# A change to a kernel

A Trainium2 kernel in raw Bass. Each change is traced through the code before it is run; then its result is given, and at the end why.

## The inputs

From the reference program:

~~~python
D_MODEL = 1024
BATCH = 1
SEQ = 512
DEPTH = 1
CHUNK = 64
D_RNN = 1024
RNN_BLOCKS = 16
RNN_BLOCK_DIM = D_RNN // RNN_BLOCKS
CONV_WIDTH = 4
LRU_C = 8.0
N_HEADS = 16
N_KV_HEADS = 4
HEAD_DIM = 64
D_ATTN = N_HEADS * HEAD_DIM
D_KV = N_KV_HEADS * HEAD_DIM
IDX_HEADS = 8
IDX_DIM = 64
TOPK_MAX = 256
D_FF = 4 * D_MODEL
N_BRANCHES = 2
EPS = 1e-6
SPLITS = (D_RNN, D_RNN, D_ATTN, D_KV, D_KV, IDX_HEADS * IDX_DIM, IDX_DIM, IDX_HEADS, N_BRANCHES * D_MODEL)
D_IN = D_RNN + D_RNN + D_ATTN + D_KV + D_KV + IDX_HEADS * IDX_DIM + IDX_DIM + IDX_HEADS + N_BRANCHES * D_MODEL
MEM_LEN = 256
GLA_HEADS = 4
GLA_DK = 64
GLA_DV = 128
GLA_RANK = 16
GLA_TAU = 16.0
GLA_CHUNK = 64
SWA_HEADS = 8
SWA_KV_HEADS = 2
SWA_DH = 64
WINDOW = 128
REL_BUCKETS = 32
REL_MAX_DIST = 128
CROSS_HEADS = 4
CROSS_DH = D_MODEL // CROSS_HEADS
D_FF_2 = 2816
CONV_WIDTH_2 = 3
GLA_KW = GLA_HEADS * GLA_DK
GLA_VW = GLA_HEADS * GLA_DV
SWA_QW = SWA_HEADS * SWA_DH
SWA_KVW = SWA_KV_HEADS * SWA_DH
def setup_inputs(seed=0):
    out = dict(first_inputs(seed))
    for name, value in second_inputs(seed + 1).items():
        if name != "x":
            out[name + "_2"] = value
    return out
def setup_inputs(seed=0):
    import zlib
    import numpy as np
    out = dict(_drawn_inputs(seed))
    spreads = {}
    factors = {'norm1_w': 3.591,
     'rg_ba': 8.0,
     'rg_bx': 8.0,
     'q_norm_w': 8.0,
     'k_norm_w': 8.0,
     'idx_k_norm_w': 6.307,
     'gate_b': 8.0,
     'norm2_w': 2.814,
     'norm_mix_2': 4.761,
     'b_alpha_2': 3.636,
     'gla_gain_2': 8.0,
     'sinks_2': 45.048,
     'norm_cross_2': 8.0,
     'norm_mem_2': 8.0,
     'norm_ffn_2': 15.76,
     'conv_b_2': 32.405,
     'norm_final_2': 8.076}
    for name, (base, spread) in spreads.items():
        noise = np.random.default_rng([zlib.crc32(name.encode()), seed]).standard_normal(out[name].shape)
        drawn = base * np.exp(spread * noise) if base else spread * noise
        out[name] = __import__('jax').numpy.asarray(drawn.astype(out[name].dtype))
    for name, factor in factors.items():
        out[name] = (out[name] * factor).astype(out[name].dtype)
    return out
~~~

## The kernel

This version passes the check below. Parts that the changes do not touch are left out, as marked.

~~~python
from contextlib import ExitStack
import numpy as np
import concourse.bass as bass
from concourse import mybir
F32 = mybir.dt.float32
F32R = mybir.dt.float32r
BF16 = mybir.dt.bfloat16
I32 = mybir.dt.int32
ALU = mybir.AluOpType
ACT = mybir.ActivationFunctionType
AX = mybir.AxisListType.X
ds = bass.ds
P = 128
T = 512
D = 1024
KT = D // P
# ... lines 17 to 19 left out
SLOTS = 4
# ... lines 21 to 25 left out
J_RNN = 17
# ... lines 27 to 41 left out
NVEC = 0
for _name, _n in (("norm1", 8), ("conv_w", 32), ("conv_b", 8), ("ba", 8), ("bx", 8), ("lam", 8), ("qn", 1),
                  ("kn", 1), ("ikn", 1), ("gate_b", 16), ("norm2", 8), ("mix", 8), ("b_alpha", 2), ("gla", 1),
                  ("sinks", 8), ("cross", 8), ("mem", 8), ("ffn", 8), ("conv_w2", 132), ("conv_b2", 44),
                  ("final", 8)):
    VEC[_name] = NVEC
    NVEC += _n
# ... lines 49 to 54 stand in the diff
GELU_B = 0.044715
class Steps:
    def __init__(self, eng, sem):
        self.eng, self.sem, self.n, self.more = eng, sem, 0, 0
    def did(self, ins):
        ins.then_inc(self.sem, 1)
        self.n += 1
    def wait(self):
        self.eng.wait_ge(self.sem, self.more + self.n)
    def enter(self, i, per):
        self.more = self.more + i * per
        return self.n
    def leave(self, began, count, per, more):
        assert self.n - began == per, (self.n - began, per)
        self.n, self.more = began + per * count, more
def heads_of_tile(t):
    return (t, 4 + t) if t < 4 else (4 + t, 8 + t)
def build(nc, w_all, x_t, mem_t, vecs, consts, sel_c, rg_w, consts2, row_table, out):
    with ExitStack() as ctx:
        def sb(name, shape, dt=F32):
            return ctx.enter_context(nc.sbuf_tensor(name, shape, dt))
        def sem(name):
            return ctx.enter_context(nc.semaphore(name))
# ... lines 78 to 80 left out
        a_hi = sb("a_hi", [P, KT, T], F32R)
        a_lo = sb("a_lo", [P, KT, T], F32R)
        b_hi = sb("b_hi", [P, KT, T], F32R)
        b_lo = sb("b_lo", [P, KT, T], F32R)
        vec = sb("vec", [P, NVEC])
        cst = sb("cst", [P, 4 * P + 4])
        ident = cst[:, 0:P]
        unseen = cst[:, P:P + 64]
        masked = cst[:, P + 64:2 * P]
        halves = cst[:, 2 * P:2 * P + 2]
        ones2 = cst[:, 2 * P + 2:2 * P + 4]
# ... lines 92 to 98 stand in the diff
        acc = sb("acc", [P, T])
        row = acc
        rstd = sb("rstd", [P, T])
        arena = sb("arena", [P, 38, T])
        x = arena[:, 30:38, :]
        def tiles(i, n=1):
            return arena[:, i:i + n, :]
# ... lines 106 to 109 left out
        kz = tiles(20, 4)
        vz = tiles(24, 4).rearrange("p g (t c) -> p g t c", c=P)
# ... lines 112 to 120 left out
        gate = arena[:, 19, :]
        sg1 = tiles(20, 8)
        act_t = tiles(0, 2)
        act_s = tiles(2, 2)
        PAD = 8
        rx = [flat(tiles(32, 2))[:, 0:PAD + T], flat(tiles(34, 2))[:, 0:PAD + T]]
        rg = [arena[:, 0, :], arena[:, 1, :]]
        rc = [arena[:, 2, :], arena[:, 3, :]]
# ... lines 129 to 135 stand in the diff
        w_alpha = c2[:, 0:256]
        rel_rows = c2[:, 256:384]
        bucket = c2[:, 384:768]
        g_qd = tiles(19, 4)
        g_ki = tiles(23, 2)
        g_ke = tiles(25, 2).rearrange("p a b -> p (a b)").rearrange("p (t c) -> p t c", c=256)
        g_bc = tiles(27, 2)
        g_e = arena[:, 29, :]
        g_vt = [arena[:, i, :].rearrange("p (t c) -> p t c", c=P) for i in (27, 28, 29, 0)]
# ... lines 145 to 168 left out
        job_ps = [ctx.enter_context(nc.psum_tensor(f"job{i}", [P, T], F32)) for i in range(2)]
        s_ps = [ctx.enter_context(nc.psum_tensor(f"score{i}", [P, T], F32)) for i in range(3)]
        t_ps = [ctx.enter_context(nc.psum_tensor(f"turn{i}", [P, T], F32)) for i in range(2)]
        o_ps = ctx.enter_context(nc.psum_tensor("o", [P, T], F32))
        sums = o_ps[:, 0:P].rearrange("p (t c) -> p t c", c=32)
        raw_landed = [sem(f"raw_landed{i}") for i in range(SLOTS)]
        x_landed = [sem(f"x_landed{i}") for i in range(4)]
        SEMS = {}
        def s(name):
            if name not in SEMS:
                SEMS[name] = sem(name)
            return SEMS[name]
        def vcol(name, i=0, n=1):
            if isinstance(i, int):
                return vec[:, VEC[name] + i:VEC[name] + i + n]
            return vec[:, ds(i + VEC[name], n)]
        def at(t, i):
            return t[:, i, :] if isinstance(i, int) else flat(t[:, ds(i, 1), :])
        block = ctx.enter_context(nc.Block())
        stop = build.stop
        splits = {17: 22, J_END: J_END}.get(stop, stop + 3)
# ... lines 190 to 195 stand in the diff
                    sp.wait_ge(s("lo_ready"), i * SLOTS + (sl + 1 - SLOTS))
                    sp.dma_start(raw[:, sl], w_all[ds(i * SLOTS + sl, 1)].rearrange("a p c -> p (a c)")).then_inc(
                        raw_landed[sl], 16)
# ... lines 199 to 206 stand in the diff
                    nc.gpsimd.tensor_tensor(w_lo[:, sl], raw[:, sl], w_hi[:, sl].bitcast(F32),
                                            ALU.subtract).then_inc(s("lo_ready"), 1)
            with pool.Fori(0, splits // SLOTS) as i:
                rest(i, SLOTS)
            rest(splits // SLOTS, splits % SLOTS)
# ... lines 212 to 225 left out
        def _(pe):
            mm, tp = nc.tensor.matmul, nc.tensor.transpose
            def block_of(k, kts, hi, lo, n=T, last=7):
                sl, ps = k % SLOTS, job_ps[k % 2]
# ... lines 230 to 235 left out
            def open_job(k, m=0):
                pe.wait_ge(s("lo_ready"), 4 * m + (k + 1))
                if not (isinstance(m, int) and k + 4 * m < 2):
                    pe.wait_ge(s("job_taken"), 4 * m + (k - 1))
            def job(k, hi, lo, m=0, n=T, last=7, tiles_ready=None):
                open_job(k, m)
                if tiles_ready is None:
                    block_of(k, range(last + 1), hi, lo, n, last).then_inc(s("job_done"), 1)
                    return
                counts, base = tiles_ready
                for kt in range(last + 1):
                    pe.wait_ge(counts, base + kt + 1)
                    ins = block_of(k, [kt], hi, lo, n, last)
                ins.then_inc(s("job_done"), 1)
            def sum_stat(src, col, rhs):
                for t in range(QT):
                    ins = mm(sums[:, t, col:col + 2], src[:, t * P:t * P + P], rhs, start=True, stop=True)
                return ins
            def turn_stat(c):
                pe.wait_ge(s("st_inv"), c + 1)
                for t in range(QT):
# ... lines 257 to 263 stand in the diff
            def norm_spread(c):
# ... lines 265 to 272 stand in the diff
            job(J_IQ + 1, a_hi, a_lo)
            pe.wait_ge(s("qk_sq"), 1)
            sum_stat(sq[:, 0], 0, halves).then_inc(s("st_sum"), 1)
            job(J_IQ + 2, a_hi, a_lo)
            turn_stat(1)
            for t in range(QT):
                ins = tp(t_ps[1][:, t * P:t * P + P], p1[:, 0, t * P:t * P + P], ident)
# ... lines 280 to 282 left out
            spread(0, t_ps[0][:]).then_inc(s("qk_spread"), 1)
# ... lines 284 to 287 left out
            pe.wait_ge(s("job_taken"), 5)
# ... lines 289 to 294 left out
            job(J_V, a_hi, a_lo)
            job(J_V + 1, a_hi, a_lo)
            pe.wait_ge(s("qk_sq"), 2)
            sum_stat(sq[:, 1], 0, halves).then_inc(s("qk_sum"), 1)
            with pe.Fori(0, 2) as i:
                for k in range(4):
                    job(J_Q + k, a_hi, a_lo, m=i)
                    pe.wait_ge(s("qk_sq"), 4 * i + (k + 3))
                    for t in range(QT):
# ... lines 304 to 311 stand in the diff
                for t in range(QT):
# ... lines 313 to 324 stand in the diff
                for c in range(2):
                    ins = mm(s_ps[c][:], rgw[:, u, c * P:c * P + P], rc[u], start=True, stop=True)
                ins.then_inc(s("rnn_mm"), 1)
            def rnn_body(i, ahead):
                job(J_RNN + 2, a_hi, a_lo, m=i)
                job(J_RNN + 3, a_hi, a_lo, m=i)
                rnn_gates(0, i)
                if ahead:
                    job(J_RNN + 4, a_hi, a_lo, m=i)
# ... lines 334 to 342 left out
            def head(kvt, i, hh):
                u, half = hh // 2, hh % 2
                n, m0 = kvt * 8 + hh, i * 4
                k, m = J_MIX + n, i
                hi, lo = (a_hi, a_lo) if half == 0 else (b_hi, b_lo)
                def scores(qt, ps):
                    w = P * (qt + 1)
                    mm(ps[:, 0:w], identb[:], keep[:, qt, 0:w], start=True, stop=False)
                    mm(ps[:, 0:w], q_now[:, u, qt * P:qt * P + P], kz[:, 2 * kvt + half, 0:w],
                       start=False, stop=True).then_inc(s("att_mm"), 1)
                if half == 0:
                    pe.wait_ge(s("q_copied"), i * 2 + (kvt * 4 + u + 1))
# ... lines 355 to 360 stand in the diff
                scores(2, s_ps[2])
                block_of(k, range(3, 6), hi, lo)
                pe.wait_ge(s("att_prob"), m0 * 4 + (4 * n + 1))
                for kt in range(4):
                    ins = tp(t_ps[0][:, kt * P:kt * P + P], prob[:, 3, kt * P:kt * P + P], ident)
                ins.then_inc(s("att_turn"), 1)
                pe.wait_ge(s("att_prob"), m0 * 4 + (4 * n + 3))
                tp(t_ps[1][:, 0:P], prob[:, 0, 0:P], ident)
                for kt in range(2):
                    ins = tp(t_ps[1][:, P + kt * P:2 * P + kt * P], prob[:, 1, kt * P:kt * P + P], ident)
# ... lines 371 to 377 left out
                block_of(k, range(7, 8), hi, lo).then_inc(s("job_done"), 1)
# ... lines 379 to 416 left out
            if stop > 137:
# ... lines 418 to 426 left out
                pe.wait_ge(s("job_taken"), J_IN2 + 13)
                mm(s_ps[2][:, 0:384], rel_rows, bucket, start=True, stop=True).then_inc(s("rel_mm"), 1)
# ... lines 429 to 460 left out
                for h in range(4):
                    ps = (o_ps, s_ps[1])[h % 2]
# ... lines 463 to 473 left out
                for h in range(4):
# ... lines 475 to 478 left out
                    ins.then_inc(s("st_sum") if h == 3 else s("go_sum"), 1)
# ... lines 480 to 546 left out
            if stop > 172:
# ... lines 548 to 551 left out
                ins.then_inc(s("st_sum"), 1)
# ... lines 553 to 559 left out
                pe.wait_ge(s("job_taken"), J_OC)
# ... lines 561 to 619 left out
        def _(act):
            fn = nc.scalar.activation
            def split(k, m=0):
                sl = k % SLOTS
                act.wait_ge(raw_landed[sl], 16 * m + 16 * (k // SLOTS + 1))
                if not (isinstance(m, int) and k + 4 * m < SLOTS):
                    act.wait_ge(s("job_done"), 4 * m + (k - 3))
                fn(w_hi[:, sl], raw[:, sl], ACT.Copy).then_inc(s("hi_ready"), 1)
            def root(c):
                act.wait_ge(s("st_ms"), c + 1)
                fn(stat_cols(c), stat_cols(c), ACT.Sqrt).then_inc(s("st_root"), 1)
            def rows(c):
                act.wait_ge(s("st_turn"), c + 1)
                fn(row[:], s_ps[2][:], ACT.Copy).then_inc(s("st_row"), 1)
            def take_rstd(n, dst=None, w=T):
                act.wait_ge(s("norm_spread"), n)
                fn(rstd[:] if dst is None else dst, t_ps[0][:, 0:w], ACT.Copy).then_inc(s("rstd_ready"), 1)
            def square_tile(n, f, src):
                if 8 * n + f >= 2:
                    act.wait_ge(s("acc_done"), max(8 * n + f - 1, 1))
                fn(sq[:, f % 2, :], src, ACT.Square).then_inc(s("sq_ready"), 1)
            def prep(n, f, name, hi):
                square_tile(n, f, x[:, f, :])
                fn(hi[:, f, :], x[:, f, :], ACT.Copy, scale=vcol(name, f)).then_inc(s("xhi_ready"), 1)
            def load_x():
# ... lines 645 to 655 stand in the diff
            act.wait_ge(s("lam_step"), 2)
# ... lines 657 to 666 stand in the diff
            take_rstd(1)
            split(5)
            act.wait_ge(s("job_taken"), 1)
            act.wait_ge(s("acc_done"), 8)
            fn(sq[:, 0, :], p1[:, 0, :], ACT.Square).then_inc(s("qk_sq"), 1)
            split(6)
            root(1)
            rows(1)
            act.wait_ge(s("iw_turned"), 1)
            fn(iw, t_ps[1][:].rearrange("p (t c) -> p t c", c=P)[:, :, 64:72], ACT.Copy,
               scale=float((64 ** -0.5) * (8 ** -0.5))).then_inc(s("iw_ready"), 1)
# ... lines 678 to 682 left out
            for n in range(24):
# ... lines 684 to 687 left out
                fn(rel[:, n % 2, 0:P * (t + 1)], s_ps[n % 3][:, 0:P * (t + 1)], ACT.Relu).then_inc(s("idx_relu"), 1)
                if n == 12:
                    act.wait_ge(s("job_taken"), J_K + 1)
                    fn(sq[:, 1, :], p1[:, J_K, :], ACT.Square).then_inc(s("qk_sq"), 1)
            split(10)
            act.wait_ge(s("job_taken"), J_K + 2)
            fn(sq[:, 0, :], p1[:, J_K + 1, :], ACT.Square).then_inc(s("qk_sq"), 1)
            split(11)
            with act.Fori(0, 2) as i:
                for c in range(4):
                    split(J_Q + 3 + c, i)
# ... lines 699 to 712 stand in the diff
                def conv_head(u, i):
                    act.wait_ge(s("job_taken"), i * 4 + (J_RNN + 2 * u + 1))
                    f = i * 2 + u
                    fn(rc[u], rx[u][:, PAD:PAD + T], ACT.Identity, scale=vcol("conv_w", f + 24),
                       bias=vcol("conv_b", f)).then_inc(s("conv_head"), 1)
                def gelu_square(u, i):
                    act.wait_ge(s("job_taken"), i * 4 + (J_RNN + 2 * u + 2))
                    fn(sq[:, u, :], rg[u], ACT.Square).then_inc(s("gelu_sq"), 1)
                def rnn_decay(u, i):
                    f, n = i * 2 + u, i * 2 + (u + 1)
                    act.wait_ge(s("rnn_mm"), n)
                    fn(rr[u], s_ps[0][:], ACT.Tanh, scale=0.5, bias=half_ba_at(f)).then_inc(s("act_step"), 1)
                    fn(ri[u], s_ps[1][:], ACT.Tanh, scale=0.5, bias=half_bx_at(f)).then_inc(s("rnn_tanh"), 1)
                    act.wait_ge(s("rnn_tanh"), n)
                    fn(ra[u], rr[u], ACT.Exp, scale=half_lam_at(f), bias=half_lam_at(f)).then_inc(s("act_step"), 1)
                    fn(rr[u], rr[u], ACT.Tanh, scale=neg_half_lam_at(f), bias=neg_half_lam_at(f)).then_inc(
# ... lines 729 to 739 left out
                def rnn_pair(i, ahead):
                    act.dma_start(rgw, rg_w[ds(i * 2, 2)].rearrange("f p c -> p f c")).then_inc(
                        s("rgw_landed"), 16)
                    conv_head(0, i)
                    gelu_square(0, i)
                    split(J_RNN + 5, i)
                    conv_head(1, i)
                    split(J_RNN + 6, i)
                    gelu_square(1, i)
                    rnn_decay(0, i)
                    if ahead:
                        split(J_RNN + 7, i)
                    rnn_decay(1, i)
                    for u in range(2):
                        act.wait_ge(s("gelu_p"), i * 2 + (u + 1))
                        fn(sq[:, u, :], sq[:, u, :], ACT.Tanh).then_inc(s("gelu_tanh"), 1)
                    if ahead:
                        split(J_RNN + 8, i)
                    for u in range(2):
                        act.wait_ge(s("rnn_m"), i * 2 + (u + 1))
# ... lines 760 to 772 stand in the diff
                        for u in range(2):
                            fn(q_now[:, u, :], at(q_raw, i * 2 + (kvt * 4 + u)), ACT.Copy).then_inc(s("q_copied"), 1)
                        for hh in range(4):
                            n, half, f = kvt * 8 + hh, hh % 2, i * 2 + (kvt * 4 + hh // 2)
                            split(J_MIX + n + 3, i)
                            for e, qt in enumerate((3, 1, 0, 2)):
                                w = P * (qt + 1)
                                ps = (s_ps[2], s_ps[1], s_ps[2], s_ps[0])[qt]
                                act.wait_ge(s("att_max"), i * 16 + (4 * n + e + 1))
                                fn(prob[:, qt, 0:w], ps[:, 0:w], ACT.Exp, bias=nmax[:, qt:qt + 1],
                                   accum_out=rsum[:, qt:qt + 1]).then_inc(s("att_exp"), 1)
                            for e, qt in enumerate((3, 2)):
# ... lines 785 to 787 left out
                                fn(prob_t[:, 0:qt + 1, qt * P:qt * P + P],
                                   t_ps[0][:, 0:P * (qt + 1)].rearrange("p (k c) -> p k c", c=P),
                                   ACT.Copy).then_inc(s("turn_act"), 1)
                            if half == 0:
                                act.wait_ge(s("job_taken"), i * 4 + (J_MIX + n + 1))
                                act.wait_ge(s("params_ready"), 1)
                                fn(gate, gate, ACT.Tanh, scale=0.5, bias=scol(48, f)).then_inc(s("gate_ready"), 1)
                            else:
                                act.wait_ge(s("att_pv"), i * 4 + (n + 2))
                                fn(at(arena, f + Y_ATT), o_ps[:], ACT.Copy).then_inc(s("att_out"), 1)
            if stop > 49:
# ... lines 799 to 801 left out
                with act.Fori(0, 2) as i:
                    for c in range(4):
                        split(J_G1 + 3 + c, i)
                        fn(at(b_hi, i * 4 + c), at(y_att, i * 4 + c), ACT.Copy).then_inc(s("yhi_ready"), 1)
                        act.wait_ge(s("job_taken"), i * 4 + (J_G1 + c + 1))
                        fn(at(sg1, i * 4 + c), at(sg1, i * 4 + c), ACT.Tanh, scale=0.5,
                           bias=scol(56, i * 4 + c)).then_inc(s("sg_ready"), 1)
                with act.Fori(0, 2) as i:
                    for c in range(4):
                        split(J_OA + 3 + c, i)
                        act.wait_ge(s("mix_ready"), i * 4 + (c + 1))
                        fn(at(a_hi, i * 4 + c), at(mix, i * 4 + c), ACT.Copy, scale=0.5).then_inc(s("mhi_ready"), 1)
                for f in range(8):
                    split(J_OUT + 3 + f)
                    act.wait_ge(s("job_taken"), J_OUT + f + 1)
                    prep(1, f, "norm2", b_hi)
            if stop > 73:
                def ff_hidden(c, g, i):
                    n = g * 8 + i * 4 + (c + 1)
                    act.wait_ge(s("job_taken"), g * 16 + i * 4 + (J_FF + c + 1))
                    fn(act_s[:, c % 2, :], act_t[:, c % 2, :], ACT.Square).then_inc(s("ff_sq"), 1)
                    fn(at(a_hi, i * 4 + c), act_t[:, c % 2, :], ACT.Square).then_inc(s("fhi_ready"), 1)
# ... lines 824 to 848 left out
                for f in range(8):
                    split(J_FF + 59 + f)
                    act.wait_ge(s("job_taken"), J_FF + 57 + f)
                    prep(2, f, "mix", b_hi)
            if stop > 137:
# ... lines 854 to 863 left out
                fn(row_sb[:, 0:384], s_ps[2][:, 0:384], ACT.Copy).then_inc(s("rel_row"), 1)
                act.wait_ge(s("rel_row"), 1)
                act.dma_start(row_table, row_sb[0:8, 0:384]).then_inc(s("row_stored"), 16)
                for c in range(2):
                    act.wait_ge(s("z_min"), c + 1)
                    fn(sq[:, c, :], s_ps[c][:], ACT.Abs, bias=vcol("b_alpha", c)).then_inc(s("gla_ln"), 1)
                act.wait_ge(s("gla_ln"), 2)
                for c in range(2):
                    fn(sq[:, c, :], sq[:, c, :], ACT.Exp, scale=-1.0).then_inc(s("gla_ln"), 1)
                act.wait_ge(s("gla_ln"), 4)
                for c in range(2):
                    fn(sq[:, c, :], sq[:, c, :], ACT.Ln, bias=1.0).then_inc(s("gla_ln"), 1)
                act.wait_ge(s("row_stored"), 16)
                for c in range(2):
# ... lines 878 to 880 left out
                    else:
                        act.wait_ge(s("g_end_ready"), 1)
                        fn(g_dec, g_end, ACT.Exp, scale=1 / 16).then_inc(s("gla_dec"), 1)
                    fn(g_e, g_bc[:, c, :], ACT.Exp, scale=1 / 16).then_inc(s("gla_exp"), 1)
                    fn(sq[:, 0, :], g_bc[:, c, :], ACT.Exp, scale=-1 / 16).then_inc(s("gla_exp"), 1)
                    act.wait_ge(s("gla_left"), c + 1)
                    fn(sq[:, 1, :], sq[:, 1, :], ACT.Exp, scale=1 / 16).then_inc(s("gla_exp"), 1)
                act.wait_ge(s("gk_end"), 2)
                for h in range(4):
                    act.wait_ge(s("gv_turned"), h + 1)
                    fn(g_vt[h], t_ps[h % 2][:].rearrange("p (t c) -> p t c", c=P), ACT.Copy).then_inc(
# ... lines 892 to 910 left out
            if stop > 156:
# ... lines 912 to 959 left out
                for f in range(8):
# ... lines 961 to 965 left out
                    fn(a_hi[:, f, 0:MEM], memx[:, f, :], ACT.Copy, scale=vcol("mem", f)).then_inc(s("memhi"), 1)
            if stop > 172:
# ... lines 968 to 977 left out
                for c in range(4):
                    act.wait_ge(s("cv_turned"), c + 1)
                    fn(c_v[:, :, 2 * c * P:(2 * c + 2) * P], t_ps[c % 2][:].rearrange("p (e c) -> p e c", c=2 * P),
                       ACT.Copy).then_inc(s("cv_ready"), 1)
# ... lines 982 to 989 left out
                for c in range(4):
                    for e in range(2):
                        act.wait_ge(s("cr_turn"), 2 * c + e + 1)
                        fn(c_pt[c % 2][:, e, :], t_ps[e][:], ACT.Copy).then_inc(s("cr_pt"), 1)
                    if c < 3:
                        cross_exp(c + 1)
                    for k in range(2):
                        act.wait_ge(s("cr_pv"), 2 * c + k + 1)
                        fn(a_hi[:, 2 * c + k, :], job_ps[k][:], ACT.Copy).then_inc(s("chi_ready"), 1)
                for f in range(8):
                    split(J_OC + 3 + f)
                    act.wait_ge(s("job_taken"), J_OC + f + 1)
                    prep(4, f, "ffn", b_hi)
            if stop > 196:
                def ff2_pair(p, job0, i, f, m):
                    for u in range(2):
                        act.wait_ge(s("job_taken"), i * 4 + (job0 + u + 1))
                        col = i * 2 + (22 * u + p)
                        fn(f_c[u], f_u[u][:, PAD:PAD + T], ACT.Identity, scale=vcol("conv_w2", col + 88),
                           bias=vcol("conv_b2", col)).then_inc(s("f_head"), 1)
# ... lines 1010 to 1012 left out
                    fn(at(a_hi, i * 2 + f), f_h, ACT.Copy).then_inc(s("hhi_ready"), 1)
                k, done = J_FF2, 0
                for gi, g in enumerate(FF2_GROUPS):
# ... lines 1016 to 1035 left out
                    else:
                        for f in range(8):
                            if k + 3 + f < J_END:
                                split(k + 3 + f)
                            act.wait_ge(s("job_taken"), k + f + 1)
# ... lines 1041 to 1050 left out
        def _(dve):
            v = nc.vector
            st = Steps(dve, s("dve_step"))
            did, settle = st.did, st.wait
            def stt(out_, a, sc, b, op0=ALU.mult, op1=ALU.mult):
                return v.scalar_tensor_tensor(out=out_, in0=a, scalar=sc, in1=b, op0=op0, op1=op1)
            def tt(out_, a, b, op):
                return v.tensor_tensor(out_, a, b, op)
# ... lines 1059 to 1064 left out
            def take(k, dst, m=0, w=T, by=None):
                done(k, m)
                tt(dst, job_ps[k % 2][:, 0:w], rstd[:] if by is None else by, ALU.mult).then_inc(s("job_taken"), 1)
            def inverse(c, parts):
                dve.wait_ge(s("st_sum"), c + 1)
# ... lines 1070 to 1078 left out
            def add_square(n, f):
                dve.wait_ge(s("sq_ready"), 8 * n + f + 1)
                if f == 0:
                    v.tensor_copy(acc[:], sq[:, 0, :]).then_inc(s("acc_done"), 1)
                else:
                    dve.wait_ge(s("acc_done"), 8 * n + f)
# ... lines 1085 to 1094 stand in the diff
            settle()
            did(tt(small[:, 8:16], small[:, 8:16], small[:, 0:8], ALU.add))
            settle()
            did(ts(half_lam, small[:, 8:16], -4.0))
            did(ts(neg_half_lam, small[:, 8:16], 4.0))
# ... lines 1100 to 1108 stand in the diff
            take(J_IK, p1[:, 0, :])
            take(J_IQ, p1[:, 1, :])
            take(J_IQ + 1, p1[:, 2, :])
            inverse(1, [(rbuf[:, :, 0:2], sums[:, :, 0:2], 1.0 / 64, EPS)])
            take(J_IQ + 2, p1[:, 3, :])
            dve.wait_ge(s("qk_spread"), 1)
            dve.wait_ge(s("job_taken"), 1)
            settle()
            stt(ikz[0:64, 0, :], p1[0:64, 0, :], vcol("ikn")[0:64], t_ps[0][0:64, :]).then_inc(s("ik_normed"), 1)
# ... lines 1118 to 1136 left out
            for c in range(8):
# ... lines 1138 to 1145 left out
                take(J_Q + c, p1[:, J_Q + c, :])
            settle()
            did(v.memset(keep[:, 0, 0:64], 0.0))
            did(v.tensor_copy(keep[:, 0, 64:P], masked))
            for t in (1, 2, 3):
                w = P * (t + 1)
                ins = ts(keep[:, t, 0:w], score[:, t - 1, 0:w], (UNSEEN + TAKEN) / 2, MASKED, ALU.is_gt, ALU.mult)
                if t < 3:
                    did(ins)
# ... lines 1155 to 1164 stand in the diff
                        ps[64:128, :]).then_inc(s("qk_normed"), 1)
                else:
                    q = p1[:, J_Q + n - 2, :]
                    stt(q, q, vcol("qn"), ps[:]).then_inc(s("qk_normed"), 1)
            if stop > 17:
                def conv_tail(u, i):
                    for j in range(3):
                        dve.wait_ge(s("conv_head"), i * 2 + (u + 1)) if j == 0 else settle()
                        ins = stt(rc[u], rx[u][:, PAD - 3 + j:PAD - 3 + j + T], vcol("conv_w", i * 2 + (u + 8 * j)),
                                  rc[u], ALU.mult, ALU.add)
# ... lines 1175 to 1196 stand in the diff
                        did(tt(rt[u], ra[u], ra[u], ALU.mult))
                        settle()
                        stt(rt[u], rt[u], 1.0, rr[u], ALU.add, ALU.mult).then_inc(s("rnn_m"), 1)
                        dve.wait_ge(s("conv_done"), n)
# ... lines 1201 to 1206 stand in the diff
                        dve.wait_ge(s("rnn_root"), n)
                        did(tt(ri[u], ri[u], rt[u], ALU.mult))
# ... lines 1209 to 1222 stand in the diff
                    with dve.Fori(0, 2) as i:
                        began = st.enter(i, 20)
                        for hh in range(4):
                            n, half, f = kvt * 8 + hh, hh % 2, i * 2 + (kvt * 4 + hh // 2)
                            order = (3, 1, 0, 2)
                            def row_max(e):
                                qt = order[e]
                                w, ps = P * (qt + 1), (s_ps[2], s_ps[1], s_ps[2], s_ps[0])[qt]
                                dve.wait_ge(s("att_mm"), i * 16 + (4 * n + e + 1))
                                v.tensor_reduce(nmax[:, qt:qt + 1], ps[:, 0:w], AX, ALU.max,
# ... lines 1233 to 1255 left out
                            else:
                                done(J_MIX + n, i)
                                dve.wait_ge(s("gate_ready"), i * 2 + (kvt * 4 + hh // 2 + 1))
                                stt(at(mix, f), gate, 1.0, job_ps[(J_MIX + n) % 2][:], ALU.add,
                                    ALU.mult).then_inc(s("job_taken"), 1)
                        st.leave(began, 2, 20, 0)
            if stop > 49:
                with dve.Fori(0, 2) as i:
                    for c in range(4):
                        take(J_G1 + c, at(sg1, i * 4 + c), m=i)
                        dve.wait_ge(s("yhi_ready"), i * 4 + (c + 1))
                        tt(at(b_lo, i * 4 + c), at(y_att, i * 4 + c), at(b_hi, i * 4 + c).bitcast(F32),
                           ALU.subtract).then_inc(s("ylo_ready"), 1)
                with dve.Fori(0, 2) as i:
                    began = st.enter(i, 0)
                    for c in range(4):
# ... lines 1272 to 1275 left out
                        stt(at(sg1, f), at(sg1, f), 1.0, job_ps[(J_OA + c) % 2][:], ALU.add, ALU.mult).then_inc(
                            s("job_taken"), 1)
                        dve.wait_ge(s("job_taken"), i * 4 + (J_OA + c + 1))
                        tt(at(mix, f), at(mix, f), at(sg1, f), ALU.add).then_inc(s("mix_ready"), 1)
                        dve.wait_ge(s("mhi_ready"), n)
                        stt(at(a_lo, f), at(mix, f), 0.5, at(a_hi, f).bitcast(F32), ALU.mult,
                            ALU.subtract).then_inc(s("mlo_ready"), 1)
                    st.leave(began, 2, 0, 0)
            def add_to_x(k, f):
                done(k)
                tt(x[:, f, :], x[:, f, :], job_ps[k % 2][:], ALU.add).then_inc(s("job_taken"), 1)
                dve.wait_ge(s("job_taken"), k + 1)
            if stop > 49:
                for f in range(8):
                    dve.wait_ge(x_landed[f // 2], 32)
                    add_to_x(J_OUT + f, f)
                    prep(1, f, "norm2", b_hi, b_lo)
            if stop > 73:
                def ff_hidden(c, g, i):
# ... lines 1295 to 1299 left out
                    stt(act_t[:, c % 2, :], job_ps[k % 2][:], 0.0, rstd[:], ALU.max, ALU.mult).then_inc(
                        s("job_taken"), 1)
                    dve.wait_ge(s("fhi_ready"), n)
                    tt(at(a_lo, i * 4 + c), act_s[:, c % 2, :], at(a_hi, i * 4 + c).bitcast(F32),
                       ALU.subtract).then_inc(s("flo_ready"), 1)
                def ff_down(c, g, i):
                    done(J_FF + 8 + c, g * 4 + i)
                    xf = at(x, i * 4 + c)
                    tt(xf, xf, job_ps[(J_FF + c) % 2][:], ALU.add).then_inc(s("job_taken"), 1)
# ... lines 1309 to 1328 left out
            if stop > 137:
# ... lines 1330 to 1339 left out
                for c in range(2):
                    ts(g_bc[:, c, :], s_ps[c][:], vcol("b_alpha", c), 0.0, ALU.add, ALU.min).then_inc(
# ... lines 1342 to 1470 left out
            if stop > 172:
# ... lines 1472 to 1485 left out
                for c in range(4):
# ... lines 1487 to 1493 left out
                    for k in range(2):
                        dve.wait_ge(s("chi_ready"), 2 * c + k + 1)
                        tt(a_lo[:, 2 * c + k, :], job_ps[k][:], a_hi[:, 2 * c + k, :].bitcast(F32),
                           ALU.subtract).then_inc(s("clo_ready"), 1)
# ... lines 1498 to 1500 left out
            if stop > 196:
# ... lines 1502 to 1505 left out
                def ff2_pair(p, job0, i, f, m):
                    for u in range(2):
                        take(job0 + u, f_u[u][:, PAD:PAD + T], m=i)
                        dve.wait_ge(s("job_taken"), i * 4 + (job0 + u + 1))
                        for j in range(2):
                            dve.wait_ge(s("f_head"), i * 4 + (2 * m + u + 1)) if j == 0 else settle()
# ... lines 1512 to 1518 left out
                    tt(f_h, f_s, f_c[1], ALU.mult).then_inc(s("f_prod"), 1)
                    dve.wait_ge(s("hhi_ready"), i * 2 + (m + 1))
                    dve.wait_ge(s("f_prod"), i * 2 + (m + 1))
                    tt(at(a_lo, i * 2 + f), f_h, at(a_hi, i * 2 + f).bitcast(F32), ALU.subtract).then_inc(
                        s("hlo_ready"), 1)
                k, before = J_FF2, 0
                for gi, g in enumerate(FF2_GROUPS):
# ... lines 1526 to 1529 left out
                    with dve.Fori(first, g // 2) as i:
                        began = st.enter(i - first if first else i, 4)
# ... lines 1532 to 1535 left out
                    if gi < len(FF2_GROUPS) - 1:
                        with dve.Fori(0, 2) as i:
                            for c in range(4):
                                done(k + c, i)
                                xf = at(x, i * 4 + c)
                                tt(xf, xf, job_ps[(k + c) % 2][:], ALU.add).then_inc(s("job_taken"), 1)
# ... lines 1542 to 1548 left out
                for f in range(8):
                    stt(o_out[:, f, :], x[:, f, :], vcol("final", f), rstd[:]).then_inc(s("out_ready"), 1)
# ... lines 1551 to 1559 left out
    return np.stack([a, b], axis=1).reshape((-1,) + a.shape[1:])
def layout(i):
# ... lines 1562 to 1564 left out
    rx, rg, q, k, v, iq, ik, iw, g = np.split(w, cuts, axis=1)
# ... lines 1566 to 1576 left out
    gq, gk, gv, gr, ga, sq, sk, sv = np.split(w2, np.cumsum((256, 256, 512, 512, 16, 512, 128)), axis=1)
    swa = [t + 4 * half for t in range(4) for half in range(2)]
    sq = sq.reshape(D, 8, 64)[:, swa].reshape(D, 512)
# ... lines 1580 to 1595 left out
    vecs = [columns(i["norm1_w"][0]), columns(i["conv_w"][0].reshape(-1)), columns(i["conv_b"][0]),
# ... lines 1597 to 1602 left out
    vecs = np.concatenate(vecs, axis=1)
    assert vecs.shape == (P, NVEC)
    wa, wx = i["rg_wa"][0], i["rg_wx"][0]
    rg_w = np.zeros((8, P, 2 * P), f32)
    for n in range(16):
        r = slice(64 * (n % 2), 64 * (n % 2) + 64)
        rg_w[n // 2, r, r] = wa[n]
        rg_w[n // 2, r, P + 64 * (n % 2):P + 64 * (n % 2) + 64] = wx[n]
    p, c = np.arange(P)[:, None], np.arange(P)[None, :]
# ... lines 1612 to 1618 stand in the diff
    dist = 255 - np.arange(384)
    d = np.maximum(dist, 0)
    large = 16 + (np.log(np.maximum(d, 1).astype(f32) / f32(16)) / f32(np.log(8.0)) * f32(16)).astype(np.int32)
    buckets = np.where(d < 16, d, np.minimum(large, 31))
    inside = (dist >= 0) & (dist < 128)
    bucket = np.zeros((P, 384), f32)
    bucket[buckets[inside], np.arange(384)[inside]] = 1
    bucket[32, ~inside] = MASKED
    rel = np.zeros((P, P), f32)
# ... lines 1628 to 1648 left out
~~~

## The check

Each version is built for the chip and then run in the instruction-level simulator with its race detector on. The run must end, and the outputs must be finite and agree with the reference within bounds. A version can fail by a data race, a semaphore race, a deadlock, NaN or inf, wrong values, a read of memory that it has not written, or a refusal by the build. The simulator fills memory that was never written with NaN and refuses most reads of bytes that still belong to an earlier tile. The race detector takes semaphore waits and drains, with what follows from them, as order. Queue order serves between TensorE's matmuls and transposes, except in the row-tile case below; on another engine it does not order a compute instruction's write after an earlier compute instruction's read, whatever the distance. It also counts as data races, when nothing orders them, two engines on one PSUM bank and 32-partition quadrant, reads included; two matmuls from different row tiles of one tiling mode into one bank and quadrant; and two Pool instructions in which different Q7 cores both read or both write the same 16 partitions, the cores being counted from each operand's start partition. A wait on an engine's compute instruction covers its earlier compute instructions. Most reads of SBUF or PSUM bytes last written under another tensor's name are refused, padding included.

## Change 1, to the kernel above

~~~diff
--- before.py
+++ after.py
@@ -49,6 +49,7 @@
 UNSEEN = -2.0e38
 TAKEN = -3.0e38
 TOP_K = 128
+SEL_ROWS = 32
 Y_ATT = 9
 MASKED = -1.0e30
 GELU_A = 0.7978845608028654
@@ -92,7 +93,7 @@
         flip = cst[:, 2 * P + 4:3 * P + 4]
         in_chunk = cst[:, 3 * P + 4:4 * P + 4]
         identb = sb("identb", [P, P], BF16)
-        sel = sb("sel", [P, 10, P])
+        sel = sb("sel", [SEL_ROWS, 10, P])
         rbuf = sb("rbuf", [P, QT, P])
         small = sb("small", [P, 144])
         sq = sb("sq", [P, 2, T])
@@ -129,7 +130,7 @@
         rr = [arena[:, 4, :], arena[:, 5, :]]
         ri = [arena[:, 6, :], arena[:, 7, :]]
         ra = [arena[:, 36, :], arena[:, 37, :]]
-        rt = [arena[:, 8, :], arena[:, 17, :]]
+        rt = [arena[:, 8, :], arena[:, 19, :]]
         rgw = tiles(30, 2)[:, :, 0:2 * P]
         in2 = tiles(0, 19)
         c2 = flat(tiles(27, 2))
@@ -190,6 +191,8 @@
         @block.sync
         def _(sp):
             for sl in range(SLOTS):
+                if sl >= 1:
+                    sp.wait_ge(x_landed[sl], 16)
                 sp.dma_start(raw[:, sl], w_all[sl]).then_inc(raw_landed[sl], 16)
             with sp.Fori(1, (splits + 3) // SLOTS) as i:
                 for sl in range(SLOTS):
@@ -199,8 +202,6 @@
         @block.gpsimd
         def _(pool):
             nc.gpsimd.memset(rbuf[:], 0.0).then_inc(s("zeroed"), 1)
-            nc.gpsimd.memset(kz, 0.0).then_inc(s("zeroed"), 1)
-            nc.gpsimd.memset(vz, 0.0).then_inc(s("zeroed"), 1)
             def rest(i, slots):
                 for sl in range(slots):
                     pool.wait_ge(s("hi_ready"), i * SLOTS + (sl + 1))
@@ -257,7 +258,7 @@
                     ins = tp(s_ps[2][:, t * P:t * P + P], rbuf[:, t, :], ident)
                 ins.then_inc(s("st_turn"), 1)
             def spread(t, ps):
-                return mm(ps, sel[:, t, :], row[:], start=True, stop=True)
+                return mm(ps, sel[:, t, :], row[0:SEL_ROWS, :], start=True, stop=True)
             def norm_stat(c, n):
                 pe.wait_ge(s("acc_done"), 8 * n + 8)
                 sum_stat(acc, 0, ones2).then_inc(s("st_sum"), 1)
@@ -265,8 +266,8 @@
                 turn_stat(c)
                 pe.wait_ge(s("st_row"), c + 1)
                 spread(0, t_ps[0][:]).then_inc(s("norm_spread"), 1)
-            pe.wait_ge(s("const_landed"), 48)
             job(J_IK, a_hi, a_lo, tiles_ready=(s("xlo_ready"), 0))
+            pe.wait_ge(s("const_landed"), 32)
             norm_stat(0, 0)
             job(J_IQ, a_hi, a_lo)
             norm_spread(0)
@@ -304,8 +305,6 @@
                         ins = mm(o_ps[:, ds(i * 8 + (t * 32 + 2 * k + 2), 2)], sq[:, k % 2, t * P:t * P + P],
                                  halves, start=True, stop=True)
                     ins.then_inc(s("qk_sum"), 1)
-            pe.wait_ge(s("qk_sq"), 11)
-            sum_stat(sq[:, 0], 18, halves).then_inc(s("st_sum"), 1)
             turn_v = [t_ps[0], t_ps[1]]
             pe.wait_ge(s("iw_ready"), 1)
             for c in range(2):
@@ -313,12 +312,16 @@
                     ins = tp(turn_v[c][:, t * P:t * P + P], p1[:, J_V + c, t * P:t * P + P], ident)
                 ins.then_inc(s("v_turned"), 1)
             job(J_RNN, a_hi, a_lo)
+            pe.wait_ge(s("qk_sq"), 11)
+            sum_stat(sq[:, 0], 18, halves).then_inc(s("st_sum"), 1)
             job(J_RNN + 1, a_hi, a_lo)
             turn_stat(2)
             pe.wait_ge(s("st_row"), 3)
+            pe.wait_ge(s("vz_ready"), 2)
             for n in range(10):
-                pe.wait_ge(s("vz_ready"), 2) if n < 2 else pe.wait_ge(s("qk_normed"), n)
-                spread(n, t_ps[n % 2][:]).then_inc(s("qk_spread"), 1)
+                if n >= 4:
+                    pe.wait_ge(s("qk_normed"), n - 3)
+                spread(n, (t_ps + s_ps)[n % 4][:]).then_inc(s("qk_spread"), 1)
             def rnn_gates(u, i):
                 pe.wait_ge(s("conv_done"), i * 2 + (u + 1))
                 pe.wait_ge(s("rgw_landed"), (i + 1) * 16)
@@ -355,6 +358,8 @@
                 scores(3, s_ps[0])
                 scores(1, s_ps[1])
                 scores(0, s_ps[2])
+                if hh == 1:
+                    pe.wait_ge(s("rlo_ready"), 8)
                 open_job(k, m)
                 block_of(k, range(0, 3), hi, lo)
                 pe.wait_ge(s("att_exp"), m0 * 4 + (4 * n + 3))
@@ -645,11 +650,11 @@
                 for c in range(4):
                     act.dma_start(x[:, 2 * c:2 * c + 2, :],
                                   x_t[2 * c:2 * c + 2].rearrange("k p t -> p k t")).then_inc(x_landed[c], 16)
+            act.dma_start(vec[:], vecs).then_inc(s("vec_landed"), 16)
             load_x()
-            act.dma_start(vec[:], vecs).then_inc(s("const_landed"), 16)
             act.dma_start(cst[:], consts).then_inc(s("const_landed"), 16)
             act.dma_start(sel[:], sel_c).then_inc(s("const_landed"), 16)
-            act.wait_ge(s("const_landed"), 48)
+            act.wait_ge(s("vec_landed"), 16)
             fn(small[:, 0:8], vcol("lam", 0, 8), ACT.Abs).then_inc(s("lam_step"), 1)
             act.wait_ge(s("lam_step"), 1)
             fn(small[:, 0:8], small[:, 0:8], ACT.Exp, scale=-1.0).then_inc(s("lam_step"), 1)
@@ -657,10 +662,13 @@
             fn(small[:, 0:8], small[:, 0:8], ACT.Ln, bias=1.0).then_inc(s("lam_step"), 1)
             for f in range(8):
                 act.wait_ge(x_landed[f // 2], 16)
-                prep(0, f, "norm1", a_hi)
-                if f in (2, 4, 6):
-                    split(f // 2 - 1)
-            split(3)
+                fn(a_hi[:, f, :], x[:, f, :], ACT.Copy, scale=vcol("norm1", f)).then_inc(s("xhi_ready"), 1)
+                if f == 0:
+                    split(0)
+            for f in range(8):
+                if f in (0, 3, 6):
+                    split(1 + f // 3)
+                square_tile(0, f, x[:, f, :])
             root(0)
             split(4)
             rows(0)
@@ -699,14 +707,14 @@
                     act.wait_ge(s("job_taken"), i * 4 + (J_Q + c + 1))
                     act.wait_ge(s("qk_sum"), i * 4 + (c + 1))
                     fn(sq[:, (c + 1) % 2, :], at(p1, i * 4 + (J_Q + c)), ACT.Square).then_inc(s("qk_sq"), 1)
-            root(2)
-            act.wait_ge(s("zeroed"), 3)
+            act.wait_ge(s("kv_zeroed"), 2)
             for c in range(2):
                 act.wait_ge(s("v_turned"), c + 1)
                 v4 = t_ps[c][:].rearrange("p (t c) -> p t c", c=P)
                 fn(vz[:, 2 * c, :, 0:64], v4[:, :, 0:64], ACT.Copy)
                 fn(vz[:, 2 * c + 1, :, 64:128], v4[:, :, 64:128], ACT.Copy).then_inc(s("vz_ready"), 1)
             split(J_RNN + 3)
+            root(2)
             split(J_RNN + 4)
             rows(2)
             if stop > 17:
@@ -760,13 +768,12 @@
                         fn(rt[u], rt[u], ACT.Sqrt, scale=0.25).then_inc(s("rnn_root"), 1)
                     for u in range(2):
                         act.wait_ge(s("rnn_y"), i * 2 + (u + 1))
-                        fn(at(b_hi, i * 2 + u), rc[u], ACT.Copy).then_inc(s("rhi_ready"), 1)
+                        fn(at(b_hi, i * 2 + u), rt[u], ACT.Copy).then_inc(s("rhi_ready"), 1)
                 with act.Fori(0, 3) as i:
                     rnn_pair(i, True)
                 rnn_pair(3, False)
             if stop > 33:
                 act.wait_ge(s("qk_normed"), 10)
-                act.wait_ge(s("rlo_ready"), 8)
                 act.sem_inc(s("att_out"), 1)
                 for kvt in range(2):
                     with act.Fori(0, 2) as i:
@@ -1085,10 +1092,18 @@
                     tt(acc[:], acc[:], sq[:, f % 2, :], ALU.add).then_inc(s("acc_done"), 1)
             def prep(n, f, name, hi, lo):
                 add_square(n, f)
+                lo_part(n, f, name, hi, lo)
+            def lo_part(n, f, name, hi, lo):
                 dve.wait_ge(s("xhi_ready"), 8 * n + f + 1)
                 stt(lo[:, f, :], x[:, f, :], vcol(name, f), hi[:, f, :].bitcast(F32), ALU.mult,
                     ALU.subtract).then_inc(s("xlo_ready"), 1)
-            dve.wait_ge(s("const_landed"), 48)
+            dve.wait_ge(s("vec_landed"), 16)
+            for f in range(8):
+                dve.wait_ge(x_landed[f // 2], 16)
+                lo_part(0, f, "norm1", a_hi, a_lo)
+            for f in range(8):
+                add_square(0, f)
+            dve.wait_ge(s("const_landed"), 32)
             v.tensor_copy(identb[:], ident).then_inc(s("identb_ready"), 1)
             did(ts(small[:, 8:16], vcol("lam", 0, 8), -1.0, 0.0, ALU.mult, ALU.max))
             dve.wait_ge(s("lam_step"), 3)
@@ -1100,9 +1115,8 @@
             did(ts(half_ba, vcol("ba", 0, 8), 0.5))
             did(ts(half_bx, vcol("bx", 0, 8), 0.5))
             ts(half_gb, vcol("gate_b", 0, 16), 0.5).then_inc(s("params_ready"), 1)
-            for f in range(8):
-                dve.wait_ge(x_landed[f // 2], 16)
-                prep(0, f, "norm1", a_hi, a_lo)
+            v.memset(kz, 0.0).then_inc(s("kv_zeroed"), 1)
+            v.memset(vz, 0.0).then_inc(s("kv_zeroed"), 1)
             did(v.memset(ikz, 0.0))
             norm_inverse(0)
             dve.wait_ge(s("rstd_ready"), 1)
@@ -1155,10 +1169,10 @@
             ins.then_inc(s("keep_ready"), 1)
             inverse(2, [(rbuf[:, :, 0:4], sums[:, :, 0:4], 1.0 / 64, EPS),
                         (rbuf[:, :, 4:20], sums[:, :, 4:20], 1.0, 64 * EPS)])
-            dve.wait_ge(s("zeroed"), 3)
+            dve.wait_ge(s("kv_zeroed"), 2)
             for n in range(10):
                 dve.wait_ge(s("qk_spread"), n + 2)
-                ps = t_ps[n % 2]
+                ps = (t_ps + s_ps)[n % 4]
                 if n < 2:
                     did(stt(kz[0:64, 2 * n, :], p1[0:64, J_K + n, :], vcol("kn")[0:64], ps[0:64, :]))
                     stt(kz[64:128, 2 * n + 1, :], p1[64:128, J_K + n, :], vcol("kn")[64:128],
@@ -1175,22 +1189,21 @@
                         if j < 2:
                             did(ins)
                     ins.then_inc(s("conv_done"), 1)
-                for u in range(2):
-                    did(v.memset(rx[u][:, 0:PAD], 0.0))
-                settle()
-                with dve.Fori(0, 4) as i:
-                    began = st.enter(i, 16)
-                    for u in range(2):
-                        take(J_RNN + 2 * u, rx[u][:, PAD:PAD + T], m=i)
-                        take(J_RNN + 2 * u + 1, rg[u], m=i)
-                        dve.wait_ge(s("job_taken"), i * 4 + (J_RNN + 2 * u + 2))
-                        conv_tail(u, i)
+                def rnn_pair(i, ahead):
+                    dve.wait_ge(s("job_taken"), i * 4 + (J_RNN + 1))
+                    conv_tail(0, i)
+                    take(J_RNN + 2, rx[1][:, PAD:PAD + T], m=i)
+                    take(J_RNN + 3, rg[1], m=i)
+                    dve.wait_ge(s("job_taken"), i * 4 + (J_RNN + 4))
+                    conv_tail(1, i)
                     for u in range(2):
                         n = i * 2 + (u + 1)
                         dve.wait_ge(s("gelu_sq"), n)
                         did(ts(sq[:, u, :], sq[:, u, :], GELU_A * GELU_B, GELU_A, ALU.mult, ALU.add))
                         settle()
                         tt(sq[:, u, :], sq[:, u, :], rg[u], ALU.mult).then_inc(s("gelu_p"), 1)
+                    if ahead:
+                        take(J_RNN + 4, rx[0][:, PAD:PAD + T], m=i)
                     for u in range(2):
                         n = i * 2 + (u + 1)
                         dve.wait_ge(s("rnn_a"), n)
@@ -1201,6 +1214,8 @@
                         did(stt(ri[u], ri[u], 1.0, rc[u], ALU.add, ALU.mult))
                         dve.wait_ge(s("gelu_tanh"), n)
                         did(stt(sq[:, u, :], sq[:, u, :], 1.0, rg[u], ALU.add, ALU.mult))
+                    if ahead:
+                        take(J_RNN + 5, rg[0], m=i)
                     settle()
                     for u in range(2):
                         n = i * 2 + (u + 1)
@@ -1209,14 +1224,23 @@
                         settle()
                         did(v.tensor_tensor_scan(rr[u], ra[u], ri[u], 0.0, ALU.mult, ALU.add))
                         settle()
-                        stt(rc[u], sq[:, u, :], 0.5, rr[u]).then_inc(s("rnn_y"), 1)
+                        stt(rt[u], sq[:, u, :], 0.5, rr[u]).then_inc(s("rnn_y"), 1)
                     for u in range(2):
                         n = i * 2 + (u + 1)
                         dve.wait_ge(s("rhi_ready"), n)
                         dve.wait_ge(s("rnn_y"), n)
-                        tt(at(b_lo, i * 2 + u), rc[u], at(b_hi, i * 2 + u).bitcast(F32), ALU.subtract).then_inc(
+                        tt(at(b_lo, i * 2 + u), rt[u], at(b_hi, i * 2 + u).bitcast(F32), ALU.subtract).then_inc(
                             s("rlo_ready"), 1)
-                    st.leave(began, 4, 16, 0)
+                for u in range(2):
+                    did(v.memset(rx[u][:, 0:PAD], 0.0))
+                settle()
+                take(J_RNN, rx[0][:, PAD:PAD + T])
+                take(J_RNN + 1, rg[0])
+                with dve.Fori(0, 3) as i:
+                    began = st.enter(i, 16)
+                    rnn_pair(i, True)
+                    st.leave(began, 3, 16, 0)
+                rnn_pair(3, False)
             if stop > 33:
                 dve.wait_ge(s("qk_normed"), 10)
                 for kvt in range(2):
@@ -1612,7 +1636,7 @@
     first = (p < 64) + 0 * np.arange(64)
     consts = np.concatenate([(p == c), first * UNSEEN, first * MASKED, p < 64, p >= 64, np.ones((P, 2)),
                              p + c == P - 1, (p <= c) & (p // 64 == c // 64)], axis=1).astype(f32)
-    sel = np.zeros((P, 10, P), f32)
+    sel = np.zeros((SEL_ROWS, 10, P), f32)
     for t in range(10):
         sel[2 * t, t, 0:64] = 1
         sel[2 * t + 1, t, 64:128] = 1
~~~

### Trace

1. The hunks, in order.
 - `SEL_ROWS = 32` is added and `sel` goes from 128 to 32 partitions.
 - `rt[1]` moves from arena 17 to 19.
 - The sync engine waits on `x_landed[sl]` before raw slots 1 to 3.
 - Pool loses the `kz` and `vz` memsets.
 - `spread` contracts 32 rows.
 - PE's const wait moves after job J_IK and drops from 48 to 32.
 - `sum_stat(…18…)` moves after `job(J_RNN)`. The ten spreads rotate over t0, t1, s0, s1.
 - PE waits `rlo_ready` 8 at `hh == 1`.
 - ACT sends `vec` first under `vec_landed`. Its x pass is split into hi copies, then squares. `root(2)` moves. The RNN copy reads `rt`, and its `rlo_ready` wait goes.
 - DVE splits `prep`, memsets `kz`/`vz` under `kv_zeroed`, and takes RNN jobs one pair ahead. The RNN output goes to `rt`.
 - The host `sel` has 32 rows.

2. `sel` and `spread`. Entries are at rows 2t and 2t+1 with t up to 9, so the last row is 19, below 32. `sums` has 32 columns per token tile. Both operands start at partition 0 and have 32 partitions. The DMA fills all of `sel`, and `rows` writes all of `row`. Only row tile 0 is used in the 32-row mode, so no second row tile of that mode meets it in a bank. The values are unchanged, since the dropped rows of `sel` were zero.

3. Loads. `vec_landed` reaches 16 from one DMA. `const_landed` reaches 32 only when both `cst` and `sel` have fully landed. The Trainium skill says that only the full count of 16 per DMA means landed, and both waits ask for full totals. PE's J_IK job uses only weights, `a_hi` and `a_lo`, so the later const wait is harmless. `ident` on DVE is read after `wait_ge(s("const_landed"), 32)`. A further printed wait for 48 does not exist; left-out lines cannot be judged.

4. Could the new start block? ACT copies `a_hi[0]`, runs `split(0)`, then the other seven copies. DVE `lo_part` f needs `xhi_ready` f+1, which has no dependence on squares. ACT square f ≥ 2 waits `acc_done` max(f−1, 1), and DVE reaches `add_square` after eight `lo_part`s. For f=2 that means f=0 is consumed; for f=7, the sixth is, so the slot f%2 is free. Splits stay in order 0, 1, 2, 3, and 4 comes after `root(0)`. PE's J_IK needs `lo_ready` 1 and `xlo_ready` 8; both come. The sync waits need only x loads that ACT issues unconditionally. No cycle.

5. Zeroing. The DVE memsets write arena 20 to 27, which formerly Pool zeroed at the start, and increment `kv_zeroed` twice. ACT waits 2 before its `vz` copies, and DVE waits 2 before its `kz` writes. `zeroed` now stops at 1, from `rbuf`. Both printed waits for 3 were replaced. The order of `rbuf` before `inverse(0)` comes from PE's wait on `lo_ready` before J_IK, which covers Pool's earlier memset, and DVE's wait on `st_sum` in `inverse`.

6. `root(2)` order. ACT does the `vz` copies, `split(J_RNN + 3)`, `root(2)`, `split(J_RNN + 4)`, `rows(2)`. PE does the v turns, job 17, the sum (third `st_sum`), job 18, then `turn_stat(2)`. Job 17 needs split 17, done in the loop that ends at J_Q+10 = 19. Split 20 needs `job_done` 17, and the Q jobs supply it. `inverse(2)` needs `st_sum` 3, available before job 18. Nothing circles. `sq[:, 0]` is next written by `gelu_square(0)`, after `rows(2)`, whose `st_turn` wait covers PE's sum read.

7. Bank rotation. For n=0, 1 the waits `vz_ready` 2 and `st_row` 3 cover ACT's reads of t0 and t1. For n=2, 3 the same `st_row` covers ACT's earlier Relu reads of s0 and s1. For n=4 the wait is `qk_normed` 1, the reader of n=0; for n=9 it is 6, the reader of n=5. DVE uses the same `(t_ps + s_ps)[n % 4]`. `rnn_gates` later writes s0 and s1 after `conv_done`, a DVE increment behind all the norms.

8. RNN takes ahead. Does J_RNN+4 overwrite `rx[0]` while it is read? ACT's read is covered by `conv_head`. DVE's own last read increments `conv_done`; PE waits on that in `rnn_gates(0, i)` before `job(J_RNN + 4)`, and `take` waits `job_done`. Ordered, not by queue alone. J_RNN+5 into `rg[0]`: the reader is u=0's `did(stt(sq…, rg[u]))`, and u=1's `settle()` follows it. ACT's read is under `gelu_sq`. Next pair, `rg[0]` is read after `job_taken` J_RNN+4+4i, and `rx[0]` after J_RNN+1+4i.

9. `rx[1]` and `rg[1]` at trip 1: the `conv_done` n wait and the settles of trip 0 cover the old reads.

10. Could ACT's `conv_head(0, i+1)` overwrite `rc[0]` too early, now that `job_taken` comes early? ACT first passes both `rnn_y` waits of pair i, and those follow DVE's `rc` reads. PE's reads were covered by `rnn_mm`.

11. `rt` as output. `stt(rt[u], …)` comes after a settle covering the read of `rt` in `ri*rt`. At the next trip DVE writes `rt` after `rnn_a`. The chain is: `rlo` read, later `conv_done`, PE `rnn_mm`, ACT, `rnn_a`. That orders the write after the same-engine read.

12. Step count: conv 4, gelu 2, middle 6, last 4, total 16. `leave(began, 3, 16, 0)` gives 48, and `rnn_pair(3, False)` adds 16 plainly, `more` being 0 again. Jobs for i=3 stop at J_RNN+15, matching PE's ahead flag.

13. Attention without ACT's `rlo_ready` wait. b operands are first used at `hh == 1`, after PE's wait for 8; total increments are 8. ACT's `prob` writes follow `att_max`, a DVE increment behind the last `rlo` read. `gate` shares arena 19 with `rt[1]`: its write at `hh == 0` waits `job_done`, which PE issues after `att_exp`, itself behind `att_max`, so the old read is covered. The place of `q_now` is left out; moving `rt[1]` off tile 17 leaves no printed overlap.

14. Weighing: no printed line yields a fault. The riskiest access is the early `rx[0]` overwrite, closed by `conv_done` in `rnn_gates` before `job(J_RNN + 4)`. The remaining doubt is in left-out lines: where `q_now` lies, and other users of `sel`. The forecast is a pass.

Verdict before the run: it passes the check (chance of passing: 82 in 100).

### Result

The version passed the check.

## Why change 1 passed

A near version failed with a data race:

~~~text
RaceCondition: Single-core race (core 0)
WRITE(arena) without proper synchronization with prior op READ(arena) which is DVE instruction #225, but this WRITE is only synchronized with DVE instructions through #224.
Prior Instruction I-8053 : DVE TensorTensor out=[dt.float32r@b_lo_set:R[DVE_tmp_8060][[4096, 128], [1, 512]]] in=[dt.float32@arena_set+1024:[[19456, 128], [1, 512]], dt.float32@b_hi_set:R[DVE_tmp_8058][[4096, 128], [1, 512]]] op=AluOpType.subtract  update:S[rlo_ready]++1
[cut]
~~~

From that version to this one:

~~~diff
--- before.py
+++ after.py
@@ -769,5 +769,5 @@
                     for u in range(2):
                         act.wait_ge(s("rnn_y"), i * 2 + (u + 1))
-                        fn(at(b_hi, i * 2 + u), rc[u], ACT.Copy).then_inc(s("rhi_ready"), 1)
+                        fn(at(b_hi, i * 2 + u), rt[u], ACT.Copy).then_inc(s("rhi_ready"), 1)
                 with act.Fori(0, 3) as i:
                     rnn_pair(i, True)
@@ -1225,10 +1225,10 @@
                         did(v.tensor_tensor_scan(rr[u], ra[u], ri[u], 0.0, ALU.mult, ALU.add))
                         settle()
-                        stt(rc[u], sq[:, u, :], 0.5, rr[u]).then_inc(s("rnn_y"), 1)
+                        stt(rt[u], sq[:, u, :], 0.5, rr[u]).then_inc(s("rnn_y"), 1)
                     for u in range(2):
                         n = i * 2 + (u + 1)
                         dve.wait_ge(s("rhi_ready"), n)
                         dve.wait_ge(s("rnn_y"), n)
-                        tt(at(b_lo, i * 2 + u), rc[u], at(b_hi, i * 2 + u).bitcast(F32), ALU.subtract).then_inc(
+                        tt(at(b_lo, i * 2 + u), rt[u], at(b_hi, i * 2 + u).bitcast(F32), ALU.subtract).then_inc(
                             s("rlo_ready"), 1)
                 for u in range(2):
~~~

The weak place is `rc[0]` at the turn from one RNN pair to the next. DVE now takes `J_RNN + 4` in the middle of pair i. ACT's `conv_head(0, i+1)` waits only for that take (`i * 4 + (J_RNN + 2 * u + 1)`), so it no longer waits for the end of pair i. In the kernel before the change the same take stood at the top of the next trip, behind the `rlo_ready` subtracts, and a wait on it covered them.

The near version wrote the RNN product to `rc[u]` and subtracted from it. Its message names that DVE subtract, reading `arena_set+1024`, tile 2, which is `rc[0]`. The writing instruction is cut; it is likely ACT's `conv_head`. ACT had waited on `rnn_y`, so it was ordered through #224, likely the `rnn_y` of u=1, but not through #225.

With `rt[u]` as output, `rc` has no reader after `rnn_y`, which ACT awaits. The next write of `rt[u]` follows `rnn_a`, behind the next pair's `conv_done`, which DVE signals after the subtract. ACT's own read of `rt` is closed by `rhi_ready`. The deciding rule is the check's: a wait on an engine's compute instruction covers its earlier compute instructions, not its later ones.

On a chip. No chip run of this version is shown, and a pass in the simulator leaves that open.

The trace in hindsight. The forecast was right. Steps 10 and 11 decided it: `rnn_y` follows the last DVE read of `rc`, and `rt` is rewritten only after `rnn_a`. Recounted: 4+2+6+4 = 16 dids, 48 over three trips; spread waits `qk_normed` 1 to 6 for n = 4 to 9. Step 13's remark on where `q_now` lies rested on left-out lines. The pass settles this doubt for the simulator only.

To carry over. When a producer's take is moved ahead within a loop trip, list every wait that used its count and check which later reads in the old order that wait also covered.
